# A change to a kernel

A Trainium2 kernel in raw Bass. Each change is traced through the code before it is run; then its result is given, and at the end why.

## The inputs

From the reference program:

~~~python
D_MODEL = 1024
BATCH = 1
SEQ = 256
DEPTH = 2
CHUNK = 64
N_EVEN = (DEPTH + 1) // 2
N_ODD = DEPTH // 2
POOL_WINDOWS = (2, 4, 8, 16)
N_POOL_GROUPS = 4
POOL_WIDTH = D_MODEL // 2
POOL_GROUP = POOL_WIDTH // N_POOL_GROUPS
SB_HEAD_DIM = 64
SB_HEADS = (D_MODEL // 2) // SB_HEAD_DIM
SB_WIDTH = SB_HEADS * SB_HEAD_DIM
SB_BLOCK = 128
IN_WIDTH = POOL_WIDTH + 3 * SB_WIDTH
MIX_WIDTH = POOL_WIDTH + SB_WIDTH
RW_HEAD = 64
RW_HEADS = D_MODEL // RW_HEAD
W_LORA = 64
A_LORA = 64
G_LORA = 160
GN_EPS = 64e-5
N_EXPERTS = 64
TOP_K = 8
N_GROUPS = 8
TOPK_GROUPS = 4
EXPERT_FF = 256
SHARED_FF = 256
ROUTED_SCALE = 2.5
MOE_BLOCK = 128
DN_ALPHA = (2.0 * DEPTH) ** 0.25
DN_BETA = (8.0 * DEPTH) ** -0.25
LN_EPS = 1e-5
kernel_name = 'hybrid_pool_stickbreak_rwkv7_moe'
~~~

The reference program's inputs, by name, type and shape:

~~~text
x: float32 [1, 256, 1024]
ln_mix_g: float32 [2, 1024]
ln_mix_b: float32 [2, 1024]
ln_ffn_g: float32 [2, 1024]
ln_ffn_b: float32 [2, 1024]
ab_w_in: float32 [1, 1024, 2048]
ab_pool_w: float32 [1, 4, 128, 128]
ab_pool_scale: float32 [1, 512]
ab_w_out: float32 [1, 1024, 1024]
rw_mu: float32 [1, 6, 1024]
rw_w_r: float32 [1, 1024, 1024]
rw_w_k: float32 [1, 1024, 1024]
rw_w_v: float32 [1, 1024, 1024]
rw_w_w1: float32 [1, 1024, 64]
rw_w_w2: float32 [1, 64, 1024]
rw_w0: float32 [1, 1024]
rw_a1: float32 [1, 1024, 64]
rw_a2: float32 [1, 64, 1024]
rw_a0: float32 [1, 1024]
rw_g1: float32 [1, 1024, 160]
rw_g2: float32 [1, 160, 1024]
rw_k_k: float32 [1, 1024]
rw_k_a: float32 [1, 1024]
rw_r_k: float32 [1, 16, 64]
rw_lnx_g: float32 [1, 1024]
rw_lnx_b: float32 [1, 1024]
rw_w_o: float32 [1, 1024, 1024]
moe_w_router: float32 [2, 1024, 64]
moe_e_bias: float32 [2, 64]
moe_w_gate: float32 [2, 64, 1024, 256]
moe_w_up: float32 [2, 64, 1024, 256]
moe_w_down: float32 [2, 64, 256, 1024]
moe_ws_gate: float32 [2, 1024, 256]
moe_ws_up: float32 [2, 1024, 256]
moe_ws_down: float32 [2, 256, 1024]
~~~

## The kernel

This version passes the check below. Parts that the changes do not touch are left out, as marked.

~~~python
import math
from contextlib import ExitStack
import numpy as np
import concourse.bass as bass
from concourse import mybir
P = 128
D = 1024
T = 256
TT = T // P
KT = D // P
E = 64
FF = 256
# ... lines 13 to 20 left out
PAIRS = E // 2
QUADS = E // 4
H0 = 8
HD = 64
CH = 64
# ... lines 26 to 32 left out
CB = 256
# ... lines 34 to 40 left out
ds = bass.ds
class Link:
    def __init__(self, eng, sem):
        self.eng, self.sem, self.base, self.n = eng, sem, 0, 0
# ... lines 45 to 47 left out
    def sync(self):
        self.eng.wait_ge(self.sem, self.base + self.n)
# ... lines 50 to 55 left out
def program(nc, a):
    ctx = ExitStack()
    with ctx:
        def sb(name, shape, dt=F32):
            return ctx.enter_context(nc.sbuf_tensor(name, shape, dt))
        def sem(name):
            return ctx.enter_context(nc.semaphore(name))
# ... lines 63 to 65 left out
        RING = sb("RING", [P, 3, 6144])
# ... lines 67 to 72 left out
        before = sb("before", [P, P])
        bones = sb("bones", [P, P])
# ... lines 75 to 80 left out
        m01 = sb("m01", [P, T])
        MU = sb("MU", [P, 6, KT])
        VEC = sb("VEC", [P, 8, KT])
        V_W0, V_A0, V_KK, V_KA, V_RK, V_LG, V_LB, V_1KA = range(8)
# ... lines 85 to 94 left out
        PS = ctx.enter_context(nc.psum_tensor("PS", [P, 8, 512], F32))
# ... lines 96 to 112 left out
        flat = RING[:, :, :].rearrange("p s f -> p (s f)")
# ... lines 114 to 170 left out
        WB = ax(2, 2048)
# ... lines 172 to 174 left out
        UQK = a0_(12, T)
# ... lines 176 to 188 left out
        PSC = a0b(4)
# ... lines 190 to 194 left out
        KTT = a1_(KT, T)
        SG = a1_(KT, T)
        AT = a1_(KT, T)
        RT = a1_(KT, T)
        assert a1_.at == 12288
        SGRT = AR[:, mix0:12288].rearrange("p (n k t) -> p n k t", n=4, k=KT)[:, 1::2]
        V1 = a1_(TT, D)
        GTT = a1_(KT, T)
        XX = a1_(KT, T)
        YTK = XX.rearrange("p k t -> p (k t)").rearrange("p (t d) -> p t d", t=TT)
        BONT = a1_(TT, 16)
# ... lines 206 to 209 left out
        DCE = a1_(NCH, KT)
        l1x = a1_.at
        XM = a1_(2, KT, T)
        LH = a1_(4, T)
        g2b = a1_(D)
        a1s = Area(flat, 12288, 18432)
# ... lines 216 to 227 stand in the diff
        area_b = Area(flat, 6144, 18432)
        def take(*shape):
            n = int(np.prod(shape))
            return (area_a if area_a.at + n <= area_a.end else area_b)(*shape)
        half_rows = [slice(0, CH), slice(CH, P)]
        R1 = take(2, KT, CH)
        LB = R1.rearrange("p n k t -> p (n k t)")
        LG = take(D)
        DG = [take(KT, CH) for _ in range(2)]
        XI = [take(KT, CH) for _ in range(2)]
# ... lines 238 to 240 left out
        GMB = [take(KT, 2, CH) for _ in range(NCH)]
        GMK = [take(KT, 2, CH) for _ in range(NCH)]
        UU = AT.rearrange("p k t -> p (k t)").rearrange("p (c k t) -> p c k t", c=NCH, k=KT)
        SS = KTT.rearrange("p k t -> p (k t)").rearrange("p (c k t) -> p c k t", c=NCH, k=KT)
        RES = xT[:, :, :].rearrange("p k t -> p (k t)").rearrange("p (t d) -> p t d", t=TT)
        WO = [WB[:, 0, :], WB[:, 1, :], SG.rearrange("p k t -> p (k t)"), RT.rearrange("p k t -> p (k t)")]
# ... lines 247 to 257 left out
        s_wl = [sem(f"mixer_chunk_loaded{b}") for b in range(2)]
        s_wo = [sem(f"mixer0_out{c}_loaded") for c in range(2, 4)]
        s_pj = sem("projection_done")
        s_pe = sem("projection_copied")
# ... lines 262 to 323 left out
        def load_chunk(sp, src, b, c):
            sp.dma_start(chunk(b), src[:, :, ds(c * CB, CB)]).then_inc(s_wl[b], 16)
# ... lines 326 to 333 left out
        def swapped(x):
            return x.rearrange("p (t a r) -> p t a r", t=TT, a=2)[:, :, ::-1, :]
        def project_heads(pe, x, base, chunks, tile0, x_whole=None):
            with pe.Fori(0, chunks // 2) as i:
                for b in range(2):
                    pe.wait_ge(s_wl[b], 16 * i + 16 * (base // 2 + 1))
                    for c in range(2):
                        pe.wait_ge(s_pe, 4 * i + (tile0 + 2 * b + c + 1))
                        for k in range(KT):
                            if k == KT // 2 and b == 0 and c == 0 and x_whole:
                                x_whole()
                            for h in range(2):
                                rhs = swapped(x[:, k, :]) if h else x[:, k, :]
                                ins = nc.tensor.matmul(PS[half_rows[h], 4 + 2 * b + c, 0:T],
                                                       chunk(b)[:, k, c * P + h * HD:c * P + (h + 1) * HD],
                                                       rhs, start=(k == 0), stop=(k == KT - 1))
                        ins.then_inc(s_pj, 1)
        def project_channels(pe, x, base, chunks, tile0, x_whole=None):
# ... lines 352 to 362 left out
        def project_tokens(pe, x, base, chunks, tile0, by_head=False):
            with pe.Fori(0, chunks // 2) as i:
                for b in range(2):
                    pe.wait_ge(s_wl[b], 16 * i + 16 * (base // 2 + 1))
                    for t in range(TT):
                        pe.wait_ge(s_pe, 4 * i + (tile0 + 2 * b + t + 1))
                        if by_head:
                            for h in range(2):
                                heads_of = lambda m: m.rearrange("p (j h d) -> p j h d", h=2, d=HD)[:, :, h, :]
                                for k in range(KT):
                                    for q in range(2):
                                        n = t * P + (q ^ h) * CH
                                        ins = nc.tensor.matmul(heads_of(PS[half_rows[q], 4 + 2 * b + t, 0:CB]),
                                                               x[:, k, n:n + CH], heads_of(chunk(b)[:, k, :]),
                                                               start=(k == 0), stop=(k == KT - 1))
                        else:
                            for k in range(KT):
                                ins = nc.tensor.matmul(PS[:, 4 + 2 * b + t, 0:CB], x[:, k, t * P:(t + 1) * P],
                                                       chunk(b)[:, k, :], start=(k == 0), stop=(k == KT - 1))
                        ins.then_inc(s_pj, 1)
# ... lines 383 to 391 left out
        def copy_tiles(s, dst, tile0, iters):
            with s.Fori(0, iters) as i:
                for n in range(4):
                    s.wait_ge(s_pj, 4 * i + (tile0 + n + 1))
                    nc.scalar.copy(dst[:, ds(4 * i + n, 1), :], PS[:, 4 + n:5 + n, 0:T]).then_inc(s_pe, 1)
# ... lines 397 to 504 left out
        def gp_mix0(g):
# ... lines 506 to 508 left out
            src, w = UQK[:, 0:4, :], 1
            for lv, dst in enumerate([WS1, WS2, WS1, WS2]):
# ... lines 511 to 516 left out
                src, w = dst, 2 * w
# ... lines 518 to 573 left out
        def act_mix0(s):
            s.sem_inc(s_pe, 4)
# ... lines 576 to 579 left out
            def turned(q):
# ... lines 581 to 589 left out
            nc.scalar.activation(FFT[:, :, 0:T], ZM[:, :, :], ACT.Sigmoid, scale=-1.0).then_inc(s_sig, 1)
            nc.scalar.activation(BET[:, :, :], ZM[:, :, :], ACT.Sigmoid).then_inc(s_sig, 1)
            for n in range(4):
                s.wait_ge(s_pj, 12 + n + 1)
                nc.scalar.copy(V0[:, n % 2, (n // 2) * CB:(n // 2) * CB + CB], PS[:, 4 + n, 0:CB]).then_inc(s_pe, 1)
            s.wait_ge(s_zm, 8)
            s.wait_ge(s_w, 1)
            nc.scalar.activation(FFT[:, :, 0:T], ZM[:, :, :], ACT.Sigmoid, scale=-1.0).then_inc(s_sig, 1)
            turned(0)
            nc.scalar.activation(BET[:, :, :], ZM[:, :, :], ACT.Sigmoid).then_inc(s_sig, 1)
            s.wait_ge(s_yp, 1)
            for g in range(4):
                nc.scalar.activation(CAT[:, g, :], PS[:, 4 + g // 2, (g % 2) * T:(g % 2) * T + T], ACT.Copy,
                                     scale=PSC[:, g:g + 1]).then_inc(s_cat, 1)
# ... lines 604 to 607 left out
        def dve_mix0(v, link):
# ... lines 609 to 611 left out
            nc.vector.reciprocal(ICN[:, :, :], ICN[:, :, :]).then_inc(s_l0c, 1)
            for q in range(TT):
# ... lines 614 to 616 left out
                for n in range(4):
                    nc.vector.scalar_tensor_tensor(
                        out=ZM[:, 2 * n:2 * n + 2, :], in0=PS[:, 4 * q + n, :].rearrange("p (h k) -> p h k", h=2),
                        scalar=HD ** -0.5, in1=MQ[:, q:q + 1, :].to_broadcast([P, 2, T]),
                        op0=ALU.mult, op1=ALU.add).then_inc(s_zm, 1)
                v.wait_ge(s_sig, 2 * q + 1)
                fl = lambda m: m.rearrange("p h k -> p (h k)")[:, ::-1]
                link(nc.vector.tensor_tensor_scan(out=fl(IPR), data0=fl(FFT), data1=fl(Z1), initial=1.0,
                                                  op0=ALU.mult, op1=ALU.add))
                link.sync()
                v.wait_ge(s_sig, 2 * q + 2)
                nc.vector.tensor_tensor(BET[:, :, :], BET[:, :, :], IPR[:, :, 1:T + 1], ALU.mult).then_inc(s_w, 1)
        s_lw = sem("lora_weights_loaded")
# ... lines 630 to 689 stand in the diff
            V = nc.vector
            flat2 = lambda m: m.rearrange("p k t -> p (k t)")
            copy_turned(v, nc.vector.tensor_copy, 2, 2)
            v.wait_ge(s_xT, 12)
            v.wait_ge(s_vec, 16 * 10)
# ... lines 695 to 701 stand in the diff
            for h in range(2):
                ks = slice(4 * h, 4 * h + 4)
                link(V.tensor_tensor(XX[:, ks, 1:T], xT[:, ks, 0:T - 1], xT[:, ks, 1:T], ALU.subtract))
                link(V.tensor_scalar(XX[:, ks, 0:1], xT[:, ks, 0:1], -1.0, None, ALU.mult))
# ... lines 706 to 740 stand in the diff
                                      PS[:, n, :], ALU.mult)
                if n < 3:
                    link(ins)
            ins.then_inc(r["key_norm_used"], 1)
            v.wait_ge(r["key_norm_used"], 1)
            link.sync()
            v.wait_ge(r["decays_ready"], 1)
            link(V.tensor_tensor(flat2(SG), flat2(T1), flat2(SG), ALU.mult))
            link(V.tensor_tensor(flat2(AT), flat2(AT), flat2(T1), ALU.mult))
            ends = T2[:, :, CH - 1::CH].rearrange("p k (t a) -> p t a k", t=TT)
            by_tile = DCE[:, :, :].rearrange("p (t a) k -> p t a k", t=TT)
            link(V.tensor_copy(by_tile[half_rows[0], :, :, :], ends[half_rows[0], :, :, :]))
            for par in range(2):
# ... lines 754 to 759 stand in the diff
                                             in1=RT[:, k, :], op0=ALU.mult, op1=ALU.mult)
            ins.then_inc(r["bonus_terms_ready"], 1)
            v.wait_ge(r["bonus_terms_ready"], 1)
            link(V.tensor_tensor(flat2(RT), flat2(RT), flat2(T2), ALU.mult))
            link(V.tensor_tensor(flat2(KTT), flat2(KTT), flat2(T3), ALU.mult))
            link.sync()
            v.sem_inc(r["operands_ready"], 1)
            v.wait_ge(s_pj, PROJECTED)
            v.wait_ge(r["bonus_done"], 1)
            dve_core(v, link)
        def dve_core(v, link):
            V = nc.vector
            wide = lambda m, n: m.rearrange("p (h o) -> p h o", o=1).to_broadcast([P, n, CH])
            bank = lambda b: PS[:, b, :].rearrange("p (k t) -> p k t", k=KT)
            mask = MKC[:, :, :].rearrange("p (o m) t -> p o (m t)", o=1).to_broadcast([P, 4, P])
            def masked(c, m, part, b):
                v.wait_ge(r["gram_done"], 4 * c + 2 * m + part + 1)
                dst = (GMB, GMK)[m][c][:, 4 * part:4 * part + 4, :, :].rearrange("p k m t -> p k (m t)")
                V.tensor_tensor(dst, PS[:, b, :].rearrange("p (k f) -> p k f", k=4), mask,
                                ALU.mult).then_inc(r["gram_masked"], 1)
            def factor(c, lv):
                w = c % 2
                v.wait_ge(r[f"product_done{w}"], (LEVELS + 1) * (c // 2) + lv + 1)
                dst, ready = (XI[w], r[f"factor_ready{w}"]) if lv else (DG[w], r[f"first_ready{w}"])
                V.tensor_tensor(dst, bank(4 * w), SM[:, lv:lv + 1, :].to_broadcast([P, KT, CH]),
                                ALU.mult).then_inc(ready, 1)
            def solution(c):
                v.wait_ge(r["solution_done"], c + 1)
                V.tensor_scalar(UU[:, c, :, :], bank(3), -1.0, None, ALU.mult).then_inc(r["solution_ready"], 1)
            def state(c):
                v.wait_ge(r["increment_done"], c + 1)
                dst, decay = SS[:, c + 1, :, :], wide(DCE[:, c, :], KT)
                if c == 0:
                    V.tensor_tensor(dst, bank(6), decay, ALU.mult).then_inc(r["state_ready"], 1)
                else:
                    link(V.tensor_tensor(dst, bank(6), SS[:, c, :, :], ALU.add))
                    link.sync()
                    V.tensor_tensor(dst, dst, decay, ALU.mult).then_inc(r["state_ready"], 1)
# ... lines 798 to 801 left out
            def normed(t):
# ... lines 803 to 806 left out
                V.tensor_scalar(RS[:, t, :], MVS[:, t, :, 1], GN_EPS, None, ALU.add).then_inc(r["variance_ready"], 1)
# ... lines 808 to 812 left out
                for part in range(2):
# ... lines 814 to 825 left out
                    V.tensor_tensor(y, y, RES[:, t, 512 * part:512 * part + 512],
                                    ALU.add).then_inc(r["normed_ready"], 1)
            def gated(t):
                for c in range(2):
                    v.wait_ge(r["result_turned"], 2 * t + c + 1)
                    n = t * P + c * CH
                    V.tensor_tensor(KTT[:, :, n:n + CH], bank(4 + 2 * t + c), GTT[:, :, n:n + CH],
                                    ALU.mult).then_inc(r["result_ready"], 1)
# ... lines 834 to 875 left out
            gated(0)
            stats(1)
            normed(1)
            gated(1)
        def act_mix1(s):
# ... lines 881 to 917 stand in the diff
            A = nc.scalar
            bank = lambda b: PS[:, b, :].rearrange("p (k t) -> p k t", k=KT)
            def turned(n):
                s.wait_ge(r["turned"], n + 1)
                t, m, part = n // 4, n % 4 // 2, n % 2
                A.copy((BTK, KTK)[m][t][:, 4 * part:4 * part + 4, :],
                       PS[:, (2, 3, 6, 7)[n % 4], :].rearrange("p (k t) -> p k t", k=4)).then_inc(r["turned_copied"], 1)
            def inverse(c, lv):
                w, wave = c % 2, c // 2
                if lv < LEVELS:
                    s.wait_ge(r[f"inverse_done{w}"], (LEVELS - 1) * wave + lv)
                    A.copy(DG[w], bank(4 * w)).then_inc(r[f"inverse_ready{w}"], 1)
                s.wait_ge(r[f"turned_inverse_done{w}"], LEVELS * wave + lv)
                A.copy(DT[c], bank(4 * w + 1)).then_inc(r[f"turned_inverse_ready{w}"], 1)
            def rhs(c):
                s.wait_ge(r["rhs_done"], c + 1)
                A.copy(R1[:, c % 2, :, :], bank(2)).then_inc(r["rhs_ready"], 1)
            def y_out(c):
                s.wait_ge(r["y_done"], c + 1)
                for h in range(2):
                    rows = token_rows(h, c)
# ... lines 939 to 941 left out
            def deviation(t):
                s.wait_ge(r["variance_ready"], t + 1)
                A.activation(RS[:, t, :], RS[:, t, :], ACT.Sqrt).then_inc(r["deviation_ready"], 1)
            def scale(t):
# ... lines 946 to 978 left out
            A.activation(UU[:, NCH - 1, :, :], bank(3), ACT.Copy, scale=-1.0).then_inc(r["solution_ready"], 1)
# ... lines 980 to 984 left out
        def gp_mix1(g):
            G = nc.gpsimd
            link = L[0]
            flat2 = lambda m: m.rearrange("p k t -> p (k t)")
            g.wait_ge(s_ln, 2 * TT)
            link(G.memset(OWN, 1.0))
            link(G.memset(WIN, 0.0))
            link.sync()
            for pattern, base, mult in (([[1, D]], 0, -HD), ([[-1, D]], HD - 1, HD)):
                link(G.affine_select(out=OWN, in_=OWN, compare_op=ALU.is_ge, fill=0.0, base=base, pattern=pattern,
                                     channel_multiplier=mult))
                link.sync()
# ... lines 997 to 1009 stand in the diff
                                     V1[:, t, :].rearrange("p (h d) -> p h d", h=16),
                                     BONT[:, t, :].rearrange("p (h o) -> p h o", o=1).to_broadcast([P, 16, HD]),
                                     ALU.mult))
                link.sync()
                G.tensor_tensor(RES[:, t, :], RES[:, t, :], LB, ALU.add).then_inc(r["residual_ready"], 1)
# ... lines 1015 to 1018 left out
        def unit(g, c):
            g.wait_ge(r["gram_masked"], 4 * c + 2)
            low = GMB[c][:, :, 0, :]
            nc.gpsimd.tensor_tensor(low, low, E64[:, :].rearrange("p (o t) -> p o t", o=1).to_broadcast([P, KT, CH]),
                                    ALU.add).then_inc(r["unit_ready"], 1)
        def seed(g, c):
            g.wait_ge(r["unit_ready"], c + 1)
            nc.gpsimd.tensor_tensor(DT[c], GMB[c][:, :, 0, :],
                                    SMT[:, :].rearrange("p (o t) -> p o t", o=1).to_broadcast([P, KT, CH]),
# ... lines 1028 to 1090 stand in the diff
            pe_core(pe)
        def pe_core(pe):
            mm = nc.tensor.matmul
            col = lambda k: slice(k * CH, (k + 1) * CH)
            values = lambda k, h, c: V1[token_rows(h, c), c // 2, k * P + h * HD:k * P + (h + 1) * HD]
            def grams(c, m, part, b):
                n = 4 * c + 2 * m + part
                if n >= 8:
                    pe.wait_ge(r["gram_masked"], {8: 3, 9: 4, 10: 7, 11: 8}.get(n, n - 3))
                for k, h in core[8 * part:8 * part + 8]:
                    cols = token_cols(h, c)
                    ins = mm(PS[token_rows(h, c), b, (k % 4) * P:(k % 4) * P + P], (AT, KTT)[m][half_rows[h], k, cols],
                             SGRT[half_rows[h], :, k, cols], start=True, stop=True)
                ins.then_inc(r["gram_done"], 1)
            def product(c, lv):
                w, wave = c % 2, c // 2
                if lv == 0:
                    pe.wait_ge(r["unit_ready"], c + 1)
# ... lines 1109 to 1112 left out
                for k, h in core:
                    rows = token_rows(h, c)
# ... lines 1115 to 1117 left out
            def inverse(c, lv):
# ... lines 1119 to 1124 left out
                if lv < LEVELS:
                    for k, h in core:
                        rows = token_rows(h, c)
                        ins = mm(PS[rows, 4 * w, col(k)], DT[c][rows, k, :], XI[w][rows, k, :], start=True, stop=True)
                    ins.then_inc(r[f"inverse_done{w}"], 1)
                for k, h in core:
                    rows = token_rows(h, c)
                    ins = mm(PS[rows, 4 * w + 1, col(k)], XI[w][rows, k, :], DT[c][rows, k, :], start=True, stop=True)
                ins.then_inc(r[f"turned_inverse_done{w}"], 1)
            def turn(n):
                t, m, part, b = n // 4, n % 4 // 2, n % 2, (2, 3, 6, 7)[n % 4]
                if n < 4:
                    pe.wait_ge(r["gram_masked"], 13 + n)
                else:
                    pe.wait_ge(r["turned_copied"], n - 3)
# ... lines 1140 to 1142 left out
                ins.then_inc(r["turned"], 1)
            def rhs_values(c):
# ... lines 1145 to 1148 left out
                for k, h in core:
                    rows = token_rows(h, c)
                    ins = mm(PS[rows, 2, col(k)], GMK[c][rows, k, 0, :], values(k, h, c), start=(k == 0), stop=(c == 0),
                             skip_group_check=True)
                ins.then_inc(r["rhs_begun"] if c else r["rhs_done"], 1)
            def rhs_state(c):
                pe.wait_ge(r["rhs_begun"], c)
                pe.wait_ge(r["state_ready"], c)
                for k, h in core:
                    rows = token_rows(h, c)
# ... lines 1159 to 1161 left out
            def solve(c):
# ... lines 1163 to 1167 left out
                for k, h in core:
                    rows = token_rows(h, c)
                    ins = mm(PS[rows, 3, col(k)], DT[c][rows, k, :], R1[rows, c % 2, k, :], start=True, stop=True)
                ins.then_inc(r["solution_done"], 1)
            def grow_values(c):
                if c:
                    pe.wait_ge(r["state_ready"], c)
                for k, h in core:
                    rows = token_rows(h, c)
                    mm(PS[half_rows[h], 6, col(k)], KTK[c // 2][rows, k, h * HD:(h + 1) * HD], values(k, h, c),
                       start=(k == 0), stop=False, skip_group_check=True)
            def grow_solution(c):
                pe.wait_ge(r["solution_ready"], c + 1)
                for k, h in core:
                    rows = token_rows(h, c)
# ... lines 1183 to 1185 left out
            def result_state(c):
# ... lines 1187 to 1190 left out
                ins.then_inc(r["y_begun"], 1)
            def result(c):
                if c % 2:
                    pe.wait_ge(r["y_begun"], c)
                for k, h in core:
                    rows = token_rows(h, c)
                    mm(PS[rows, 7, col(k)], GMK[c][rows, k, 1, :], values(k, h, c), start=(c == 0 and k == 0), stop=False,
                       skip_group_check=True)
                pe.wait_ge(r["solution_ready"], c + 1)
                for k, h in core:
                    rows = token_rows(h, c)
                    ins = mm(PS[rows, 7, col(k)], GMB[c][rows, k, 1, :], UU[rows, c, k, :], start=False, stop=True,
                             skip_group_check=True)
                ins.then_inc(r["y_done"], 1)
            def turn_result(t):
                for part in range(2):
                    pe.wait_ge(r["normed_ready"], 2 * t + part + 1)
                    for c in range(2):
                        for k, h in core[8 * part:8 * part + 8]:
                            rows = token_rows(h, c)
                            ins = mm(PS[half_rows[h], 4 + 2 * t + c, col(k)],
                                     YTK[rows, t, k * P + h * HD:k * P + (h + 1) * HD], ident[rows, rows],
                                     start=True, stop=True)
# ... lines 1214 to 1223 stand in the diff
            product(0, 0)
            product(1, 0)
            grams(2, 0, 0, 2)
            grams(2, 0, 1, 3)
            product(0, 1)
            product(1, 1)
# ... lines 1230 to 1311 left out
            pe.wait_ge(r["result_ready"], 4)
# ... lines 1313 to 1324 left out
        def moe_view(l):
# ... lines 1326 to 1343 left out
            def prefetch(sp):
# ... lines 1345 to 1350 left out
            def loads(sp):
# ... lines 1352 to 1358 left out
                with sp.Fori(1, PAIRS // 2) as i:
                    for half in range(2):
                        sp.wait_ge(q["gate_up_done"], 2 * i + (half - 1) + past["gate_up_done"])
                        for s in range(2):
                            load_gate_up(sp, 4 * i + 2 * half + s, 2 * half + s)
# ... lines 1364 to 1369 stand in the diff
                    sp.wait_ge(q["over_list"], 1)
                    rounds = nc.sync.value_load(cnti[0:1, 2 * l + 1:2 * l + 2], min_val=1, max_val=NOV // 2)
                    with sp.Fori(0, rounds) as i:
                        sp.wait_ge(q["over_free"], i + 1)
                        for s in range(2):
                            e = nc.sync.value_load(elist[0:1, ds(2 * i + s, 1)], min_val=0, max_val=E - 1)
# ... lines 1376 to 1432 left out
            def shared_down(pe, t, h, opens):
                for f in range(FT):
                    ins = nc.tensor.matmul(PS[:, 2 * t + h, :], HS[:, f, t * P:(t + 1) * P],
                                           wslot(-1)[2][:, f, h * 512:(h + 1) * 512], start=(opens and f == 0), stop=True,
                                           skip_group_check=True)
# ... lines 1438 to 1851 left out
        moe = [moe_view(l) for l in range(2)]
# ... lines 1853 to 1918 left out
~~~

## The check

Each version is built for the chip and then run in the instruction-level simulator with its race detector on. The run must end, and the outputs must be finite and agree with the reference within bounds. A version can fail by a data race, a semaphore race, a deadlock, NaN or inf, wrong values, a read of memory that it has not written, or a refusal by the build. The simulator fills memory that was never written with NaN and refuses most reads of bytes that still belong to an earlier tile. The race detector takes semaphore waits and drains, with what follows from them, as order. Queue order serves between TensorE's matmuls and transposes, except in the row-tile case below; on another engine it does not order a compute instruction's write after an earlier compute instruction's read, whatever the distance. It also counts as data races, when nothing orders them, two engines on one PSUM bank and 32-partition quadrant, reads included; two matmuls from different row tiles of one tiling mode into one bank and quadrant; and two Pool instructions in which different Q7 cores both read or both write the same 16 partitions, the cores being counted from each operand's start partition. A wait on an engine's compute instruction covers its earlier compute instructions. Most reads of SBUF or PSUM bytes last written under another tensor's name are refused, padding included.

## Change 1, to the kernel above

~~~diff
--- before.py
+++ after.py
@@ -216,12 +216,14 @@
         w1 = a1s(KT, 64)
         a1w = a1s(KT, 64)
         g1 = a1s(KT, 160)
-        w2 = a1s(D)
-        a2 = a1s(D)
+        w2a2 = a1s(D)
+        g1b = a1s(KT, 4, 32)
         g2a = a1s(D)
         SSQ = a1s(T)
         a1t = Area(flat, 6144, 12288)
         T1, T2, T3 = a1t(KT, T), a1t(KT, T), a1t(KT, T)
+        XMIX = [XM[:, 0, :, :], XM[:, 1, :, :], T3]
+        RWC = [flat[:, 0:2048], flat[:, 2048:4096], WB[:, 0, :], WB[:, 1, :]]
         gfl = GTT.rearrange("p k t -> p (k t)")
         OWN, WIN = gfl[:, 0:D], gfl[:, D:D + 2 * P]
         area_a = Area(AR, l1x, AFL)
@@ -630,60 +632,63 @@
         s_xm = sem("mixed_input_ready")
         s_lh = sem("lora_hidden_done")
         s_lhc = sem("lora_hidden_ready")
-        names = ["head_maps_ready", "keys_scaled", "key_squares_ready", "head_squares_done",
+        names = ["head_maps_ready", "keys_scaled", "head_squares_done",
                  "head_squares_guarded", "root_ready", "norm_ready", "norm_spread", "log_decay_ready", "key_norm_used",
                  "keys_mixed", "decays_ready", "bonus_terms_ready", "bonus_done", "bonus_ready", "operands_ready",
-                 "norm_params_loaded", "gram_done", "gram_masked", "unit_ready", "turned", "turned_copied",
+                 "norm_params_loaded", "low_ranks_out", "low_ranks_copied", "gate_weights_copied",
+                 "gate_out", "gram_done", "gram_masked", "unit_ready", "turned", "turned_copied",
                  "residual_ready", "rhs_done", "rhs_ready", "solution_done", "solution_ready", "increment_done",
                  "state_ready", "y_done", "y_copied", "variance_ready", "deviation_ready", "scales_ready", "scaled",
-                 "normed_ready", "result_turned", "result_ready", "out2_loaded", "out3_loaded", "rhs_begun", "y_begun"]
+                 "normed_ready", "result_turned", "result_ready", "rhs_begun", "y_begun"]
         names += [n + str(w) for w in range(2) for n in ("seed_ready", "first_ready", "product_done", "factor_ready",
                                                          "inverse_done", "inverse_ready", "turned_inverse_done",
                                                          "turned_inverse_ready")]
         r = {n: sem("rwkv_" + n) for n in names}
-        L1F = 10
-        TK, TW, TA, TR, TV, TG = range(16, 64, 8)
-        PROJECTED = 64
+        s_rw = [*s_wl, *s_wo]
+        s_lg = sem("gate_weights_loaded")
+        RW0 = (16 * 5, 16 * 5, 16, 16)
+        TK, TR, TV = range(16, 40, 8)
+        PROJECTED = 40
         core = [(k, h) for k in range(KT) for h in range(2)]
         def token_rows(h, c):
             return half_rows[(c % 2) ^ h]
         def token_cols(h, c):
             q = 2 * (c // 2) + ((c % 2) ^ h)
             return slice(q * CH, (q + 1) * CH)
+        def load_rw(sp, src, c):
+            sp.dma_start(RWC[c].rearrange("p (k c) -> p k c", k=KT), src[:, :, c * CB:(c + 1) * CB]).then_inc(s_rw[c], 16)
+        w_key, w_rec, w_val = [a[name][0].rearrange("(p k) c -> p k c", k=KT) for name in ("rw_w_k", "rw_w_r", "rw_w_v")]
         def sp_mix1(sp):
             sp.wait_ge(s_res, 2 * TT)
-            wk, wr, wv = [a[name][0].rearrange("(p k) c -> p k c", k=KT) for name in ("rw_w_k", "rw_w_r", "rw_w_v")]
-            for c in range(2):
-                load_chunk(sp, wk, c, c)
             for dst, src in [(w1, a["rw_w_w1"][0].rearrange("(p k) c -> p k c", k=KT)),
                              (a1w, a["rw_a1"][0].rearrange("(p k) c -> p k c", k=KT)),
-                             (w2[0:64, :], a["rw_w_w2"][0]), (a2[0:64, :], a["rw_a2"][0])]:
+                             (w2a2[0:64, :], a["rw_w_w2"][0]), (w2a2[64:128, :], a["rw_a2"][0])]:
                 sp.dma_start(dst, src).then_inc(s_lw, 16)
-            for c in range(2, 4):
-                sp.wait_ge(s_pj, TK + 2 * (c - 1))
-                load_chunk(sp, wk, c % 2, c)
             load_ln(sp, 2)
-            for src, ready in ((wr, (TK + 6, TK + 8, TR + 2, TR + 4)), (wv, (TR + 6, TR + 8, TV + 2, TV + 4))):
-                for c in range(4):
-                    sp.wait_ge(s_pj, ready[c])
-                    load_chunk(sp, src, c % 2, c)
-                    if src is wr and c == 1:
-                        for dst, s_ in [(g1, a["rw_g1"][0].rearrange("(p k) c -> p k c", k=KT)),
-                                        (g2a, a["rw_g2"][0][0:P, :]), (g2b[0:32, :], a["rw_g2"][0][P:160, :])]:
-                            sp.dma_start(dst, s_).then_inc(s_lw, 16)
+            for dst, src in [(g1, a["rw_g1"][0].rearrange("(p k) c -> p k c", k=KT)), (g2a, a["rw_g2"][0][0:P, :])]:
+                sp.dma_start(dst, src).then_inc(s_lg, 16)
+            for j in range(4):
+                sp.dma_start(g2b[32 * j:32 * j + 32, :], a["rw_g2"][0][P:160, :]).then_inc(s_lg, 16)
+            for c in range(4):
+                sp.wait_ge(s_pj, TK + 2 * c + 2)
+                load_rw(sp, w_rec, c)
+            for c in range(4):
+                sp.wait_ge(s_pj, TR + 2 * c + 2)
+                load_rw(sp, w_val, c)
+            sp.wait_ge(s_pj, TV + 4)
+            moe[1]["prefetch"](sp)
             wo = a["rw_w_o"][0].rearrange("(k p) c -> p k c", p=P)
             for c in range(2):
                 sp.wait_ge(s_pj, TV + 6 + 2 * c)
-                load_chunk(sp, wo, c, c)
-            sp.wait_ge(s_pj, PROJECTED)
+                sp.dma_start(WO[c].rearrange("p (k c) -> p k c", k=KT),
+                             wo[:, :, c * CB:(c + 1) * CB]).then_inc(s_rw[2 + c], 16)
             sp.wait_ge(r["bonus_done"], 1)
             for dst, name in ((LG, "rw_lnx_g"), (LB, "rw_lnx_b")):
                 sp.dma_start(dst, a[name][0:1, :].to_broadcast([P, D])).then_inc(r["norm_params_loaded"], 16)
-            moe[1]["prefetch"](sp)
             sp.wait_ge(r["y_done"], NCH)
             for c in range(2, 4):
                 sp.dma_start(WO[c].rearrange("p (k c) -> p k c", k=KT),
-                             wo[:, :, c * CB:(c + 1) * CB]).then_inc(r[f"out{c}_loaded"], 16)
+                             wo[:, :, c * CB:(c + 1) * CB]).then_inc(s_rw[c - 2], 16)
             for e in range(2):
                 moe[1]["load_expert"](sp, e, e)
         def dve_mix1(v, link):
@@ -695,7 +700,7 @@
             link(V.tensor_scalar(VEC[:, V_1KA, :], VEC[:, V_KA, :], -1.0, 1.0, ALU.mult, ALU.add))
             def mix(buf, m, tiles=range(KT)):
                 for k in tiles:
-                    ins = V.scalar_tensor_tensor(out=XM[:, buf, k, :], in0=XX[:, k, :], scalar=MU[:, m, k:k + 1],
+                    ins = V.scalar_tensor_tensor(out=XMIX[buf][:, k, :], in0=XX[:, k, :], scalar=MU[:, m, k:k + 1],
                                                  in1=xT[:, k, :], op0=ALU.mult, op1=ALU.add)
                 ins.then_inc(s_xm, 1)
             MR, MW, MK_, MV, MA, MG = range(6)
@@ -706,35 +711,32 @@
                 link.sync()
                 mix(0, MK_, range(4 * h, 4 * h + 4))
             mix(1, MW)
+            mix(2, MA)
             v.wait_ge(s_pj, TK + 8)
-            mix(0, MA)
+            for h in range(2):
+                mix(0, MR, range(4 * h, 4 * h + 4))
             v.wait_ge(s_pe, 4 + TK + 8)
             for k in range(KT):
                 ins = V.tensor_scalar(T1[:, k, :], KTT[:, k, :], VEC[:, V_KK, k:k + 1], None, ALU.mult)
             ins.then_inc(r["keys_scaled"], 1)
+            v.wait_ge(r["head_squares_done"], 1)
+            V.tensor_scalar(SSQ, PS[:, 1, 0:T], 1e-24, None, ALU.max).then_inc(r["head_squares_guarded"], 1)
             v.wait_ge(s_lh, 1)
-            mix(1, MR)
-            v.wait_ge(s_lh, 2)
-            mix(0, MV)
-            v.wait_ge(s_pe, 4 + TW + 8)
-            for k in range(KT):
-                link(V.tensor_tensor_scan(out=T3[:, k, :], data0=m01[:, :], data1=SG[:, k, :], initial=0.0,
-                                          op0=ALU.mult, op1=ALU.add))
+            mix(1, MV)
+            for h in range(2):
+                v.wait_ge(r["low_ranks_copied"], 8 * h + 8)
+                for k in range(4 * h, 4 * h + 4):
+                    link(V.tensor_tensor_scan(out=T3[:, k, :], data0=m01[:, :], data1=SG[:, k, :], initial=0.0,
+                                              op0=ALU.mult, op1=ALU.add))
+                for k in range(4 * h, 4 * h + 4):
+                    link(V.tensor_scalar(T2[:, k, :], AT[:, k, :], VEC[:, V_KA, k:k + 1], VEC[:, V_1KA, k:k + 1],
+                                         ALU.mult, ALU.add))
             link.sync()
             V.tensor_tensor(flat2(SG), flat2(T3), flat2(SG), ALU.subtract).then_inc(r["log_decay_ready"], 1)
-            v.wait_ge(s_pe, 4 + TA + 8)
-            for k in range(KT):
-                link(V.tensor_scalar(T2[:, k, :], AT[:, k, :], VEC[:, V_KA, k:k + 1], VEC[:, V_1KA, k:k + 1],
-                                     ALU.mult, ALU.add))
-            link.sync()
+            v.wait_ge(r["root_ready"], 1)
+            V.reciprocal(SSQ, SSQ).then_inc(r["norm_ready"], 1)
             v.wait_ge(r["keys_scaled"], 1)
             V.tensor_tensor(flat2(KTT), flat2(KTT), flat2(T2), ALU.mult).then_inc(r["keys_mixed"], 1)
-            v.wait_ge(r["head_squares_done"], 1)
-            V.tensor_scalar(SSQ, PS[:, 0, 0:T], 1e-24, None, ALU.max).then_inc(r["head_squares_guarded"], 1)
-            v.wait_ge(r["root_ready"], 1)
-            V.reciprocal(SSQ, SSQ).then_inc(r["norm_ready"], 1)
-            v.wait_ge(s_pj, TR + 8)
-            mix(1, MG)
             v.wait_ge(r["norm_spread"], 1)
             for n in range(4):
                 ins = V.tensor_tensor(flat2(T1)[:, 512 * n:512 * n + 512], flat2(T1)[:, 512 * n:512 * n + 512],
@@ -754,6 +756,8 @@
                 link(V.tensor_copy(by_tile[half_rows[1], :, par, :], ends[half_rows[1], :, 1 - par, :]))
             link.sync()
             link(V.tensor_tensor(flat2(AT), flat2(AT), flat2(T3), ALU.mult))
+            v.wait_ge(s_pj, TR + 8)
+            mix(0, MG)
             v.wait_ge(s_pe, 4 + TR + 8)
             for k in range(KT):
                 ins = V.scalar_tensor_tensor(out=T1[:, k, :], in0=KTT[:, k, :], scalar=VEC[:, V_RK, k:k + 1],
@@ -881,37 +885,51 @@
             A = nc.scalar
             flat2 = lambda m: m.rearrange("p k t -> p (k t)")
             s.wait_ge(s_xT, 12)
-            copy_tiles(s, KTT, TK, 2)
+            for n in range(KT):
+                s.wait_ge(s_pj, TK + n + 1)
+                A.copy(KTT[:, n, :], PS[:, 4 + n % 4, 0:T])
+                A.activation(RT[:, n, :], PS[:, 4 + n % 4, 0:T], ACT.Square,
+                             scale=VEC[:, V_KK, n:n + 1]).then_inc(s_pe, 1)
             s.wait_ge(s_lh, 1)
             A.activation(LH[0:64, 0, :], PS[0:64, 0, 0:T], ACT.Tanh).then_inc(s_lhc, 1)
-            s.wait_ge(s_lh, 2)
-            A.copy(LH[0:64, 1, :], PS[0:64, 1, 0:T]).then_inc(s_lhc, 1)
-            for m in range(2):
-                dst = (SG, AT)[m]
-                with s.Fori(0, 2) as i:
-                    for n in range(4):
-                        s.wait_ge(s_pj, 4 * i + ((TW, TA)[m] + n + 1))
-                        A.activation(dst[:, ds(4 * i + n, 1), :].rearrange("p o t -> p (o t)"), PS[:, 4 + n, 0:T],
-                                     ACT.Sigmoid, bias=VEC[:, V_W0 + m, ds(4 * i + n, 1)]).then_inc(s_pe, 1)
+            A.copy(LH[64:128, 0, :], PS[64:128, 0, 0:T]).then_inc(s_lhc, 1)
+            def receptance(tiles):
+                for n in tiles:
+                    s.wait_ge(s_pj, TR + n + 1)
+                    A.copy(RT[:, n, :], PS[:, 4 + n % 4, 0:T]).then_inc(s_pe, 1)
+            def low_ranks(h):
+                for n in range(4 * h, 4 * h + 4):
+                    s.wait_ge(r["low_ranks_out"], n // 2 + 1)
+                    for m in range(2):
+                        A.activation((SG, AT)[m][:, n, :], PS[:, 2 * m + n % 4 // 2, (n % 2) * T:(n % 2) * T + T],
+                                     ACT.Sigmoid, bias=VEC[:, V_W0 + m, n:n + 1]).then_inc(r["low_ranks_copied"], 1)
+            def values(tiles):
+                for n in tiles:
+                    s.wait_ge(s_pj, TV + n + 1)
+                    A.copy(V1[:, n % 2, (n // 2) * CB:(n // 2) * CB + CB], PS[:, 4 + n % 4, 0:CB]).then_inc(s_pe, 1)
+            low_ranks(0)
+            receptance(range(0, 2))
+            low_ranks(1)
             s.wait_ge(r["head_squares_guarded"], 1)
             A.activation(SSQ, SSQ, ACT.Sqrt).then_inc(r["root_ready"], 1)
-            s.wait_ge(r["head_squares_done"], 1)
-            copy_tiles(s, RT, TR, 2)
+            receptance(range(2, 6))
             s.wait_ge(r["log_decay_ready"], 1)
             s.wait_ge(r["keys_mixed"], 1)
             A.activation(flat2(T2), flat2(T3), ACT.Exp, scale=-CDEC)
             A.activation(flat2(SG), flat2(SG), ACT.Exp, scale=-CDEC)
             A.activation(flat2(T3), flat2(T3), ACT.Exp, scale=CDEC).then_inc(r["decays_ready"], 1)
-            with s.Fori(0, 2) as i:
-                for n in range(4):
-                    s.wait_ge(s_pj, 4 * i + (TV + n + 1))
-                    A.copy(V1[:, n % 2, ds((2 * i + n // 2) * CB, CB)], PS[:, 4 + n, 0:CB]).then_inc(s_pe, 1)
-            s.wait_ge(s_lh, 4)
-            A.activation(LH[:, 2, :], PS[:, 2, 0:T], ACT.Sigmoid).then_inc(s_lhc, 1)
-            A.activation(LH[0:32, 3, :], PS[0:32, 3, 0:T], ACT.Sigmoid).then_inc(s_lhc, 1)
-            copy_tiles(s, GTT, TG, 2)
+            receptance(range(6, 8))
+            values(range(0, 2))
+            s.wait_ge(s_lh, 3)
+            A.activation(LH[:, 2, :], PS[:, 0, 0:T], ACT.Sigmoid).then_inc(s_lhc, 1)
+            A.activation(LH[:, 3, :], PS[:, 1, 0:T], ACT.Sigmoid).then_inc(s_lhc, 1)
+            values(range(2, 4))
             s.wait_ge(r["bonus_done"], 1)
-            A.copy(BONT[:, :, :].rearrange("p t h -> p (t h)"), PS[:, 0, 0:TT * 16]).then_inc(r["bonus_ready"], 1)
+            A.copy(BONT[:, :, :].rearrange("p t h -> p (t h)"), PS[:, 3, 0:TT * 16]).then_inc(r["bonus_ready"], 1)
+            for n in range(4):
+                s.wait_ge(r["gate_out"], n + 1)
+                A.copy(GTT[:, n::4, :], PS[:, n, :].rearrange("p (m t) -> p m t", m=2))
+            values(range(4, 8))
             s.wait_ge(s_pe, 4 + PROJECTED)
             act_core(s)
         def act_core(s):
@@ -997,13 +1015,15 @@
             link(G.tensor_copy(WIN[:, P - 2:P], bones[:, 0:P:HD]))
             link.sync()
             g.sem_inc(r["head_maps_ready"], 1)
-            g.wait_ge(r["keys_scaled"], 1)
-            G.tensor_tensor(flat2(RT), flat2(T1), flat2(T1), ALU.mult).then_inc(r["key_squares_ready"], 1)
+            g.wait_ge(s_lg, 16 * 6)
+            G.tensor_copy(g1b, g1[:, :, P:160].rearrange("p k (o c) -> p k o c", o=1).to_broadcast([P, KT, 4, 32])).then_inc(
+                r["gate_weights_copied"], 1)
             for c in range(2):
                 unit(g, c)
             for c in range(2):
                 seed(g, c)
             g.wait_ge(r["bonus_ready"], 1)
+            g.wait_ge(s_pe, 4 + PROJECTED)
             g.wait_ge(r["norm_params_loaded"], 32)
             for t in range(TT):
                 link(G.tensor_tensor(RES[:, t, :].rearrange("p (h d) -> p h d", h=16),
@@ -1028,63 +1048,106 @@
                                     ALU.mult).then_inc(r[f"seed_ready{c % 2}"], 1)
         def pe_mix1(pe):
             mm = nc.tensor.matmul
-            def hidden_low_rank(x, w, c0, m, bank):
-                for k in range(KT):
-                    ins = mm(PS[0:m, bank, 0:T], w[:, k, c0:c0 + m], XM[:, x, k, :], start=(k == 0), stop=(k == KT - 1))
-                ins.then_inc(s_lh, 1)
-            def out_heads(tile0, w, x):
-                for n in range(KT):
+            def heads_chunk(m, tile0, c, x, x_whole=None):
+                pe.wait_ge(s_rw[c], RW0[c] + 16 * (m + 1))
+                w = RWC[c].rearrange("p (k c) -> p k c", k=KT)
+                for j in range(2):
+                    n = 2 * c + j
                     pe.wait_ge(s_pe, tile0 + n + 1)
+                    for k in range(KT):
+                        if x_whole and n == 0 and k == KT // 2:
+                            pe.wait_ge(s_xm, x_whole)
+                        for h in range(2):
+                            ins = mm(PS[half_rows[h], 4 + n % 4, 0:T], w[:, k, j * P + h * HD:j * P + (h + 1) * HD],
+                                     swapped(x[:, k, :]) if h else x[:, k, :], start=(k == 0), stop=(k == KT - 1))
+                    ins.then_inc(s_pj, 1)
+            def values_chunk(c, x):
+                pe.wait_ge(s_rw[c], RW0[c] + 16 * 3)
+                heads_of = lambda m: m.rearrange("p (j h d) -> p j h d", h=2, d=HD)
+                w = RWC[c].rearrange("p (k c) -> p k c", k=KT)
+                for t in range(TT):
+                    pe.wait_ge(s_pe, TV + 2 * c + t + 1)
                     for h in range(2):
-                        ins = mm(PS[half_rows[h], 4 + n % 4, 0:T], w[:, n * P + h * HD:n * P + (h + 1) * HD],
-                                 swapped(x) if h else x, start=True, stop=True)
+                        for k in range(KT):
+                            for q in range(2):
+                                n = t * P + (q ^ h) * CH
+                                ins = mm(heads_of(PS[half_rows[q], 4 + (2 * c + t) % 4, 0:CB])[:, :, h, :], x[:, k, n:n + CH],
+                                         heads_of(w[:, k, :])[:, :, h, :], start=(k == 0), stop=(k == KT - 1))
                     ins.then_inc(s_pj, 1)
-            def out_low_rank(tile0, parts):
-                for n in range(KT):
-                    pe.wait_ge(s_pe, tile0 + n + 1)
-                    for j, (w, h) in enumerate(parts):
-                        ins = mm(PS[:, 4 + n % 4, 0:T], w[:, n * P:(n + 1) * P], h, start=(j == 0), stop=(j == len(parts) - 1))
-                    ins.then_inc(s_pj, 1)
+            def low_ranks(half):
+                if half:
+                    pe.wait_ge(r["low_ranks_copied"], 8)
+                for n in range(4 * half, 4 * half + 4):
+                    for h in range(2):
+                        for m in range(2):
+                            x = LH[half_rows[m], 0, :]
+                            ins = mm(PS[half_rows[h], 2 * m + n % 4 // 2, (n % 2) * T:(n % 2) * T + T],
+                                     w2a2[half_rows[m], n * P + h * HD:n * P + (h + 1) * HD],
+                                     swapped(x) if h else x, start=True, stop=True)
+                    if n % 2:
+                        ins.then_inc(r["low_ranks_out"], 1)
             pe_transpose(pe, 2, 0)
             pe_transpose(pe, 2, 1)
             pe.wait_ge(s_xT, 12)
             pe.wait_ge(s_xm, 1)
-            project_heads(pe, XM[:, 0, :, :], L1F, 4, TK, lambda: pe.wait_ge(s_xm, 2))
+            for c in range(4):
+                heads_chunk(0, TK, c, XMIX[0], 2)
             pe.wait_ge(s_lw, 16 * 4)
-            for n, w in enumerate((w1, a1w)):
-                pe.wait_ge(s_xm, 3 + n)
-                hidden_low_rank(1 - n, w, 0, 64, n)
-            pe.wait_ge(s_lhc, 1)
-            out_heads(TW, w2[0:64, :], LH[0:64, 0, :])
-            pe.wait_ge(s_lhc, 2)
-            out_heads(TA, a2[0:64, :], LH[0:64, 1, :])
+            pe.wait_ge(s_xm, 4)
+            for k in range(KT):
+                for m, w in enumerate((w1, a1w)):
+                    ins = mm(PS[half_rows[m], 0, 0:T], w[:, k, :], XMIX[1 + m][:, k, :], start=(k == 0), stop=(k == KT - 1))
+            ins.then_inc(s_lh, 1)
             pe.wait_ge(r["head_maps_ready"], 1)
-            pe.wait_ge(r["key_squares_ready"], 1)
+            pe.wait_ge(s_pe, 4 + TK + 8)
             for k in range(KT):
                 c0 = P - 2 - 2 * k
-                ins = mm(PS[:, 0, 0:T], WIN[:, c0:c0 + P], RT[:, k, :], start=(k == 0), stop=(k == KT - 1))
+                ins = mm(PS[:, 1, 0:T], WIN[:, c0:c0 + P], RT[:, k, :], start=(k == 0), stop=(k == KT - 1))
             ins.then_inc(r["head_squares_done"], 1)
+            pe.wait_ge(s_lhc, 2)
+            pe.wait_ge(r["head_squares_guarded"], 1)
+            low_ranks(0)
             pe.wait_ge(s_xm, 5)
-            project_heads(pe, XM[:, 1, :, :], L1F + 4, 4, TR)
+            heads_chunk(1, TR, 0, XMIX[0], 6)
+            low_ranks(1)
+            heads_chunk(1, TR, 1, XMIX[0])
+            heads_chunk(1, TR, 2, XMIX[0])
             pe.wait_ge(r["norm_ready"], 1)
+            pe.wait_ge(r["low_ranks_copied"], 16)
             for k in range(KT):
                 ins = mm(PS[:, k // 2, (k % 2) * T:(k % 2) * T + T], OWN[:, k * P:(k + 1) * P], SSQ, start=True, stop=True)
             ins.then_inc(r["norm_spread"], 1)
-            pe.wait_ge(s_xm, 6)
-            project_tokens(pe, XM[:, 0, :, :], L1F + 8, 4, TV, True)
-            pe.wait_ge(s_lw, 16 * 7)
+            heads_chunk(1, TR, 3, XMIX[0])
             pe.wait_ge(s_xm, 7)
+            values_chunk(0, XMIX[1])
+            pe.wait_ge(s_lg, 16 * 6)
+            pe.wait_ge(r["gate_weights_copied"], 1)
+            pe.wait_ge(s_xm, 8)
             pe.wait_ge(r["key_norm_used"], 1)
-            hidden_low_rank(1, g1, 0, P, 2)
-            hidden_low_rank(1, g1, P, 32, 3)
-            pe.wait_ge(s_lhc, 4)
-            out_low_rank(TG, [(g2a, LH[:, 2, :]), (g2b[0:32, :], LH[0:32, 3, :])])
+            for n, w in enumerate((g1[:, :, 0:P], g1b.rearrange("p k o c -> p k (o c)"))):
+                for k in range(KT):
+                    ins = mm(PS[:, n, 0:T], w[:, k, :], XMIX[0][:, k, :], start=(k == 0), stop=(k == KT - 1))
+                ins.then_inc(s_lh, 1)
+            values_chunk(1, XMIX[1])
             pe.wait_ge(r["bonus_terms_ready"], 1)
             for t in range(TT):
                 for k in range(KT):
-                    ins = mm(PS[:, 0, 16 * t + 2 * k:16 * t + 2 * k + 2], T1[:, k, t * P:(t + 1) * P], bones[:, 0:P:HD],
+                    ins = mm(PS[:, 3, 16 * t + 2 * k:16 * t + 2 * k + 2], T1[:, k, t * P:(t + 1) * P], bones[:, 0:P:HD],
                              start=True, stop=True)
             ins.then_inc(r["bonus_done"], 1)
+            values_chunk(2, XMIX[1])
+            pe.wait_ge(s_lhc, 4)
+            pe.wait_ge(r["bonus_ready"], 1)
+            for n in range(KT):
+                mm(PS[:, n % 4, (n // 4) * T:(n // 4) * T + T], g2a[:, n * P:(n + 1) * P], LH[:, 2, :],
+                   start=(n < 4), stop=False, skip_group_check=True)
+            for n in range(KT):
+                rows = slice(32 * (n % 4), 32 * (n % 4) + 32)
+                ins = mm(PS[:, n % 4, (n // 4) * T:(n // 4) * T + T], g2b[rows, n * P:(n + 1) * P], LH[rows, 3, :],
+                         start=False, stop=True, skip_group_check=True)
+                if n >= 4:
+                    ins.then_inc(r["gate_out"], 1)
+            values_chunk(3, XMIX[1])
             pe.wait_ge(s_pe, 4 + PROJECTED)
             pe.wait_ge(r["bonus_ready"], 1)
             pe.wait_ge(r["operands_ready"], 1)
@@ -1214,10 +1277,7 @@
                         if part:
                             ins.then_inc(r["result_turned"], 1)
             def loaded(c):
-                if c < 2:
-                    pe.wait_ge(s_wl[c], 16 * ((L1F + 12) // 2 + 1))
-                else:
-                    pe.wait_ge(r[f"out{c}_loaded"], 16)
+                pe.wait_ge(s_rw[(2, 3, 0, 1)[c]], RW0[(2, 3, 0, 1)[c]] + 16 * 4)
             for c in range(2):
                 for n in range(4):
                     grams(c, n // 2, n % 2, 4 * c + n)
@@ -1364,6 +1424,13 @@
                         sp.wait_ge(q["down1"], 2 * i + (half - 1) + past["down1"])
                         for s in range(2):
                             load_down(sp, 4 * i + 2 * half + s, 2 * half + s)
+                if l == 0:
+                    sp.wait_ge(q["shared_gate_up"], 1)
+                    for c in range(2):
+                        load_rw(sp, w_key, c)
+                    sp.wait_ge(q["gate_up_done"], PAIRS)
+                    for c in range(2, 4):
+                        load_rw(sp, w_key, c)
                 sp.wait_ge(q["count_ready"], 1 + past["count_ready"])
                 most = nc.sync.value_load(cnti[0:1, 2 * l:2 * l + 1], min_val=0, max_val=T)
                 with sp.If(most > CAP):
~~~

### Trace

1. Hunks in order.
 - Areas: w2 and a2 become w2a2; g1b added; XMIX (third entry T3) and RWC added.
 - Semaphores: names changed, s_rw/RW0/s_lg added, tile bases now TK=16, TR=24, TV=32, PROJECTED=40.
 - sp_mix1: weights go to four RWC buffers, load_ln and gate weights move earlier, prefetch moves to TV+4.
 - dve_mix1: mix order and waits change.
 - act_mix1: squares of keys, low ranks, gate in banks 0-3.
 - gp_mix1: key square removed, g1b copy and an s_pe wait added.
 - pe_mix1: rewritten order, row tiles, gate in banks 0-3.
 - `loaded` uses s_rw; MoE 0 loads the key weights.

2. Space in a1s: 512+512+1280+1024+1024+1024+256 = 5632 of 6144, the same sum as before, since g1b (8*4*32) takes the width of a2.

3. Load counts. The old base L1F=10 waited for 16*(10//2+1)=96, so s_wl stands at 80; s_wo stands at 16. Key needs 96/96/32/32, `RW0[c] + 16 * (m + 1)` with m=0. Receptance is +32, values +48. Output chunks 0,1 raise s_rw[2],[3] and 2,3 raise s_rw[0],[1]; `loaded` waits +64 with the map (2,3,0,1). Each reload of RWC[c] waits for s_pj at the end of chunk c (TK+2, TR+2, ..., TV+6, TV+8), and that PE work had waited on the preceding increment. No two loads in flight share one count.

4. Tile counts. s_pe starts at 4. Tile TK+n waits TK+n+1, so tile n-4 has been copied. TR n=6 needs 31, three receptance copies; TV t=0 needs 33, five copies; t=1 needs 34, six. ACT provides six before its decay waits. The last, values n=7, needs 40, meaning V tile 3.

5. Can the new order cycle? PE: keys, hidden, head squares, low_ranks(0), TR 0, low_ranks(1), TR 1-2, norm spread, TR 3, values 0, gate hidden, values 1, bonus, values 2, gate, values 3. DVE's guard needs only the squares; norm_ready needs root_ready, which ACT reaches after low_ranks(1) and two receptance tiles. decays_ready needs keys_mixed, which DVE issues before waiting on norm_spread. MG needs TR+8, and PE reaches that after norm_ready. PE's xm 8 follows; ACT's lh 3 follows that. ACT's bonus wait comes after values(2:4), PE's bonus before values 2. No cycle appears.

6. Mix counts: key 1,2; MW 3; MA 4; MR 5,6; MV 7; MG 8. PE waits 1/2, 4, 5/6, 7, 8. XM[0] is rewritten after TK+8 and again after TR+8; XM[1] after s_lh 1. T3 is overwritten by the scan after low_ranks_copied 8, which follows the hidden matmuls that read it.

7. Does ACT read VEC too early through `scale=VEC[:, V_KK, n:n + 1]`? Its s_pj TK+1 follows PE's s_xm 1, and DVE mixed only after `v.wait_ge(s_vec, 16 * 10)`. Ordered.

8. RT holds squares; head_squares matmuls read it after s_pe 4+TK+8 = 28. Receptance overwrites it after s_pj TR+1, behind those reads on PE.

9. PSUM row tiles. low_ranks: m=0 writes banks 0,1 from rows 0-63, m=1 banks 2,3 from rows 64-127, so no bank is shared between the row tiles. Gate g2b: n=0 and 4 both use rows 0-31 in bank 0, n=3 and 7 rows 96-127 in bank 3. The g2a matmuls are full-height, another mode. The Trainium skill's collision is between row tiles of one mode. The hidden m=0 and m=1 outputs share bank 0 in different quadrants.

10. Gate flags: n=0..3 start and clear their banks; n=4..7 at columns 256-511 find clear bits and overwrite; g2b then adds. That is the skill's first idiom for two groups in one bank. g1b gives four copies of the 32 hidden columns, so each `LH[rows, 3, :]` matches a g2b copy.

11. Engines on banks 0-3. Low ranks half 0: ACT reads 0,2 after low_ranks_out 1 while PE writes 1,3; half 1 waits for 8 copies. Bank 1 is protected by head_squares_guarded, bank 0 by lhc 2. Norm spread waits 16. Gate hidden waits key_norm_used, bonus in bank 3 likewise; gate outputs wait lhc 4 and bonus_ready. ACT reads bank n after gate_out n+1. Core grams wait s_pe 44, after the copies into GTT.

12. GTT overlays OWN and WIN; ACT writes it after gate_out, which is later on PE than both readers. GTT's DVE reads follow through s_pe 44 and the core's chain. Pool reads V1 only after the added s_pe wait.

13. LG and LB now load after bonus_done alone. They lie on R1 and LG: words 0-2047 from l1x, exactly XM[0]. XM[0]'s last reader is the gate hidden matmul, before the bonus on PE. Values 2,3 read XM[1], where DG and XI begin, written after PROJECTED.

14. Early load_ln, once behind s_pj TK+4, now follows s_res 4 directly. Could it overwrite parameters that the previous norm reads? Its body and any wait are left out, and so is its buffer. The same holds for g2b's earlier load into AR.

15. Key prefetch in MoE 0: flat 0:4096 after shared_gate_up, leaving shared down (slot part [2]) alone; WB after gate_up_done 32. The slot map and overflow slots are left out. The moe[1] prefetch waits TV+4, when RWC[0],[1] have been read; area_b begins at 6144, which agrees with slot 0 being free. g1b's readers wait for its copy, and the copy waits for s_lg 96 = six loads.

16. Counts, banks and aliases that are printed all close. The riskiest printed access is LG/LB over XM[0], closed by `sp.wait_ge(r["bonus_done"], 1)`. The residual risk is a data race from the unprinted load_ln, g2b or MoE slot placement. The forecast is a pass.

Verdict before the run: it passes the check (chance of passing: 66 in 100).

### Result

The version passed the check. It also gave the right result on a Trainium2 chip.

## Why change 1 passed

A near version failed with a semaphore race:

~~~text
SemaphoreRace: PE (I-3626) waits for semaphore $131 lora_weights_loaded >= 64, which can be met by SP (I-265) (incremented it to 16), SP (I-266) (incremented it to 32), SP (I-267) (incremented it to 48), SP (I-268) (incremented it to 64) and also by SP (I-274) (incremented it to 112), SP (I-275) (incremented it to 128), SP (I-276) (incremented it to 144), SP (I-277) (incremented it to 160): on hardware the wait may pass after either.
~~~

From that version to this one:

~~~diff
--- before.py
+++ after.py
@@ -646,4 +646,5 @@
         r = {n: sem("rwkv_" + n) for n in names}
         s_rw = [*s_wl, *s_wo]
+        s_lg = sem("gate_weights_loaded")
         RW0 = (16 * 5, 16 * 5, 16, 16)
         TK, TR, TV = range(16, 40, 8)
@@ -666,7 +667,7 @@
             load_ln(sp, 2)
             for dst, src in [(g1, a["rw_g1"][0].rearrange("(p k) c -> p k c", k=KT)), (g2a, a["rw_g2"][0][0:P, :])]:
-                sp.dma_start(dst, src).then_inc(s_lw, 16)
+                sp.dma_start(dst, src).then_inc(s_lg, 16)
             for j in range(4):
-                sp.dma_start(g2b[32 * j:32 * j + 32, :], a["rw_g2"][0][P:160, :]).then_inc(s_lw, 16)
+                sp.dma_start(g2b[32 * j:32 * j + 32, :], a["rw_g2"][0][P:160, :]).then_inc(s_lg, 16)
             for c in range(4):
                 sp.wait_ge(s_pj, TK + 2 * c + 2)
@@ -899,5 +900,5 @@
             def low_ranks(h):
                 for n in range(4 * h, 4 * h + 4):
-                    s.wait_ge(r["low_ranks_out"], n + 1)
+                    s.wait_ge(r["low_ranks_out"], n // 2 + 1)
                     for m in range(2):
                         A.activation((SG, AT)[m][:, n, :], PS[:, 2 * m + n % 4 // 2, (n % 2) * T:(n % 2) * T + T],
@@ -1015,5 +1016,5 @@
             link.sync()
             g.sem_inc(r["head_maps_ready"], 1)
-            g.wait_ge(s_lw, 16 * 10)
+            g.wait_ge(s_lg, 16 * 6)
             G.tensor_copy(g1b, g1[:, :, P:160].rearrange("p k (o c) -> p k o c", o=1).to_broadcast([P, KT, 4, 32])).then_inc(
                 r["gate_weights_copied"], 1)
@@ -1084,5 +1085,6 @@
                                      w2a2[half_rows[m], n * P + h * HD:n * P + (h + 1) * HD],
                                      swapped(x) if h else x, start=True, stop=True)
-                    ins.then_inc(r["low_ranks_out"], 1)
+                    if n % 2:
+                        ins.then_inc(r["low_ranks_out"], 1)
             pe_transpose(pe, 2, 0)
             pe_transpose(pe, 2, 1)
@@ -1119,5 +1121,5 @@
             pe.wait_ge(s_xm, 7)
             values_chunk(0, XMIX[1])
-            pe.wait_ge(s_lw, 16 * 10)
+            pe.wait_ge(s_lg, 16 * 6)
             pe.wait_ge(r["gate_weights_copied"], 1)
             pe.wait_ge(s_xm, 8)
~~~

The fragile place is the low-rank load group. PE's `pe.wait_ge(s_lw, 16 * 4)` must mean that w1, a1w and both halves of w2a2 have landed. SP now issues the six gate loads behind them, with only `load_ln(sp, 2)` between, whose body is left out, and no printed `s_pj` wait.

In the near version those six also raised s_lw. The message says the wait for 64 can be met by the increments to 16, 32, 48 and 64, and also by those to 112, 128, 144 and 160. The last four match the four g2b loads, which are loads 7 to 10 on that semaphore. The message does not list 80 and 96.

This version declares `s_lg`, sends all six gate loads to it, and has Pool and PE wait for `16 * 6` there. So s_lw can reach 64 only through its own four loads, and each s_lg wait asks for the group's full total. The same diff also makes PE raise low_ranks_out once per pair of tiles, so that ACT no longer reads a bank after tile n while PE may still write tile n+1 into that bank. The message does not report that second point. The Trainium skill's DMA page gives the rule: engines finish independently, so a later load's early increments can fill an earlier load's count. It reports stale data on trn2 from such sharing.

The kernel before the change also put three gate loads on s_lw, behind a wait for `s_pj` at TK+8. PE raises that value before its s_lw wait, so the printed wait alone does not order the two. What else protected them is not traced here.

The trace in hindsight. The forecast was right. Step 13 is false where it says that LG and LB load after bonus_done alone: SP has already waited for s_pj at TV+6 and TV+8 for the output chunks, and TV+8 is 40, which is PROJECTED. The removed wait for PROJECTED is thus still covered, and the step's conclusion holds. No step tested the s_lw wait for 64 against the gate loads issued behind it, which is the fault of the near version. Step 3 counted only the projection semaphores (80+16=96, 16+16=32), and step 15 noted s_lg 96 as six loads without asking why it is separate. Step 16's statement that printed counts close therefore skipped s_lw. Steps 4, 9, 10, 11 and 13 closed other new risks on printed lines. Steps 14 and 15 rested on left-out lines: the body of load_ln, g2b's place and the MoE slot map, with slot 0 being free a guess. The pass settles these for the simulator, and the right result on the chip agrees.

To carry over. When a change issues a second group of DMA loads close behind a first, check whether both raise one semaphore while a wait asks for only the first group's total. Either the second group's issue is ordered after that wait has passed or after all of the first group's increments, or the groups need separate semaphores or a wait for the total of both.
